# A change to a kernel

A Trainium2 kernel in Tile for eight cores. Each change is traced through the code before it is run; then its result is given, and at the end why.

## The inputs

From the reference program:

~~~python
D_MODEL = 1024
BATCH = 1
SEQ = 256
DEPTH = 1
GRID_W = 64
CTX_LEN = 256
N_HEADS = 8
N_KV_HEADS = 2
Q_PER_KV = N_HEADS // N_KV_HEADS
HEAD_DIM = 64
ATTN_WIDTH = N_HEADS * HEAD_DIM
KV_WIDTH = N_KV_HEADS * HEAD_DIM
WINDOW = 128
ATTN_BLOCK = 128
SGU_HEADS = 8
SGU_HEAD_DIM = 64
SGU_WIDTH = SGU_HEADS * SGU_HEAD_DIM
SGU_CHUNK = 128
MIX_WIDTH = ATTN_WIDTH + SGU_WIDTH
KV_START = ATTN_WIDTH
KV_END = ATTN_WIDTH + 2 * KV_WIDTH
IN_WIDTH = KV_END + 2 * SGU_WIDTH
N_EXPERTS = 32
TOP_K = 4
D_FF_EXPERT = 1024
SWIGLU_LIMIT = 7.0
SWIGLU_ALPHA = 1.702
MOE_BLOCK = 256
ROPE_THETA = 10000.0
EPS = 1e-6
N_MOD = 6
kernel_name = "hybrid_swa_sgu_moe_dit_block"
_drawn_inputs = setup_float32
def setup_float32(seed: int = 0) -> dict:
    key = jax.random.key(0)
    ks = jax.random.split(key, 27)
    f32 = jnp.float32
    def nrm(k, shape, scale):
        return jax.random.normal(k, shape, f32) * scale
    def gain(k, shape):
        return 1.0 + 0.02 * jax.random.normal(k, shape, f32)
    L = DEPTH
    return {
        "x": nrm(ks[0], (BATCH, SEQ, D_MODEL), 1.0),
        "c": nrm(ks[1], (BATCH, D_MODEL), 1.0),
        "ctx": nrm(ks[2], (BATCH, CTX_LEN, D_MODEL), 1.0),
        "c_ctx": nrm(ks[3], (D_MODEL,), 1.0),
        "w_ada": nrm(ks[4], (L, D_MODEL, N_MOD * D_MODEL), 0.5 * D_MODEL ** -0.5),
        "b_ada": nrm(ks[5], (L, N_MOD * D_MODEL), 0.02),
        "g_pre_mix": gain(ks[6], (L, D_MODEL)),
        "g_post_mix": gain(ks[7], (L, D_MODEL)),
        "g_pre_ffn": gain(ks[8], (L, D_MODEL)),
        "g_post_ffn": gain(ks[9], (L, D_MODEL)),
        "w_in": nrm(ks[10], (L, D_MODEL, IN_WIDTH), D_MODEL ** -0.5),
        "b_in": nrm(ks[11], (L, IN_WIDTH), 0.02),
        "attn_sink": nrm(ks[12], (L, N_HEADS), 0.5),
        "sgu_ln_g": gain(ks[13], (L, SGU_WIDTH)),
        "sgu_ln_b": nrm(ks[14], (L, SGU_WIDTH), 0.02),
        "sgu_w": nrm(ks[15], (L, SGU_HEADS, SGU_CHUNK, SGU_CHUNK), SGU_CHUNK ** -0.5),
        "sgu_b": gain(ks[16], (L, SGU_HEADS, SGU_CHUNK)),
        "g_attn_out": gain(ks[17], (L, ATTN_WIDTH)),
        "g_sgu_out": gain(ks[18], (L, SGU_WIDTH)),
        "w_out": nrm(ks[19], (L, MIX_WIDTH, D_MODEL), MIX_WIDTH ** -0.5),
        "b_out": nrm(ks[20], (L, D_MODEL), 0.02),
        "w_router": nrm(ks[21], (L, D_MODEL, N_EXPERTS), D_MODEL ** -0.5),
        "b_router": nrm(ks[22], (L, N_EXPERTS), 0.01),
        "w_gate_up": nrm(ks[23], (L, N_EXPERTS, D_MODEL, 2 * D_FF_EXPERT), D_MODEL ** -0.5),
        "b_gate_up": nrm(ks[24], (L, N_EXPERTS, 2 * D_FF_EXPERT), 0.02),
        "w_down": nrm(ks[25], (L, N_EXPERTS, D_FF_EXPERT, D_MODEL), D_FF_EXPERT ** -0.5),
        "b_down": nrm(ks[26], (L, N_EXPERTS, D_MODEL), 0.02),
    }
def setup_float32(seed=0):
    import zlib
    import numpy as np
    out = dict(_drawn_inputs(seed))
    spreads = {}
    factors = {'g_pre_mix': 3.45,
     'g_post_mix': 3.133,
     'g_post_ffn': 8.0,
     'attn_sink': 8.0,
     'sgu_ln_g': 5.034,
     'sgu_ln_b': 4.182,
     'sgu_b': 8.0,
     'g_attn_out': 6.46,
     'g_sgu_out': 4.519,
     'b_out': 4.286,
     'b_router': 3.298,
     'b_gate_up': 8.0,
     'b_down': 8.0}
    for name, (base, spread) in spreads.items():
        noise = np.random.default_rng([zlib.crc32(name.encode()), seed]).standard_normal(out[name].shape)
        drawn = base * np.exp(spread * noise) if base else spread * noise
        out[name] = jnp.asarray(drawn.astype(out[name].dtype))
    for name, factor in factors.items():
        out[name] = (out[name] * factor).astype(out[name].dtype)
    return out
def setup_inputs():
    return {k: jnp.asarray(v).astype(jnp.bfloat16) for k, v in setup_float32(0).items()}
~~~

## The kernel

This version passes the check below. Parts that the changes do not touch are left out, as marked.

~~~python
import numpy as np
import ml_dtypes
from contextlib import ExitStack
import concourse.bass as bass
import concourse.tile as tile
from concourse import mybir
BF = mybir.dt.bfloat16
F32 = mybir.dt.float32
F32R = mybir.dt.float32r
ACT = mybir.ActivationFunctionType
ALU = mybir.AluOpType
AX = mybir.AxisListType
ET = mybir.EngineType
PSUM = bass.MemoryType.PSUM
GROUPS = [list(range(8))]
ALL8 = ("core_a", "core_b", "hbm")
EPS = 1e-6
C = 128
CS = 96
NW = 14
NPRE = 29
def input_shard_spec():
    return {
        "sgu_w": (None, ALL8, None, None),
        "sgu_b": (None, ALL8, None),
        "sgu_ln_g": (None, ALL8),
        "sgu_ln_b": (None, ALL8),
        "attn_sink": (None, ALL8),
        "w_gate_up": (None, ALL8, None, None),
        "b_gate_up": (None, ALL8, None),
        "w_down": (None, ALL8, None, None),
        "b_down": (None, ALL8, None),
    }
def f32_consts():
    n = np.arange(256)
    inv = (10000.0 ** (-np.arange(16, dtype=np.float32) / 16)).astype(np.float32)
    ar = (n // 64).astype(np.float32)[:, None] * inv
    ac = (n % 64).astype(np.float32)[:, None] * inv
    cos = np.concatenate([np.cos(ar), np.cos(ar), np.cos(ac), np.cos(ac)], 1)
    sin = np.concatenate([-np.sin(ar), np.sin(ar), -np.sin(ac), np.sin(ac)], 1)
    tab = np.stack([cos, sin], 0).astype(np.float32)
    keys = np.zeros((4, 128, 2, 64), np.float32)
    keys[:, 0:64, 0] = 1
    keys[:, 64:128] = tab.reshape(2, 4, 64, 64).transpose(1, 2, 0, 3)
    return tab.reshape(2, 2, 128, 64).transpose(2, 0, 1, 3).reshape(128, 256).copy(), keys.reshape(4, 128, 128)
def row_consts():
    r = np.zeros((32, 8 * 128 + 256 + 5), np.float32)
    for a in range(4):
        for half in range(2):
            for j in range(4):
                c = 128 * (2 * a + half) + 32 * j
                r[8 * a + 2 * j + half, c:c + 32] = 1
    r[0:4, 1024:1088] = [[1], [0], [1], [0]]
    r[0:4, 1088:1152] = [[0], [1], [0], [1]]
    r[0:4, 1152:1280] = [[0], [1], [0], [1]]
    r[16:24, 1280] = 1
    r[:, 1281:1285] = np.arange(32)[:, None] % 4 == np.arange(4)[None, :]
    return r[:, 0:1024].astype(ml_dtypes.bfloat16), r[:, 1024:].copy()
def bf_consts():
    p = np.arange(128)
    m0 = np.where(p[None, :] > p[:, None], -1e30, 0.0)
    m1 = np.where(p[None, :] < p[:, None], -1e30, 0.0)
    lstrict = (p[:, None] < p[None, :]).astype(np.float32)
    iota = np.broadcast_to(p[None, :], (128, 128))
    sel32 = (p[:, None] % 32 == p[None, :] % 32).astype(np.float32)
    bsel = np.zeros((128, 128))
    for j in range(4):
        bsel[j, 32 * j:32 * j + 32] = 1
    return np.concatenate([m0, m1, lstrict, iota, sel32, bsel], 1).astype(ml_dtypes.bfloat16)
def kernel(tc, ins, outs):
    nc = tc.nc
    out = outs[0]
    V, S, G, T = nc.vector, nc.scalar, nc.gpsimd, nc.tensor
    pid = nc.partition_id()
    fcq, fck = f32_consts()
    fc_d = nc.inline_tensor(fcq, name="f32_consts")
    fk_d = nc.inline_tensor(fck, name="key_consts")
    rsb, rsf = row_consts()
    rs_d = nc.inline_tensor(rsb, name="row_sel")
    rc_d = nc.inline_tensor(rsf, name="row_consts")
    bc_d = nc.inline_tensor(bf_consts(), name="bf_consts")
    with ExitStack() as es:
        cp = es.enter_context(tc.tile_pool(name="cp", bufs=1))
        wp = es.enter_context(tc.tile_pool(name="wp", bufs=1))
        es.enter_context(tc.manual_schedule(engines={ET.PE, ET.DVE, ET.Activation, ET.SP}))
        def wunit(name, dt=BF):
            return wp.tile([128, 4096 if dt is BF else 2048], dt, tag="w", bufs=NW, name=name)
        def W(shape, dt, name):
            return cp.tile(shape, dt, name=name)
        warm = W([128, 1], F32, "warm")
        V.memset(warm[:], 0.0)
        crow = W([16, 128], BF, "crow")
        nc.scalar.dma_start(crow[0:8, :], ins["c_ctx"][:].rearrange("(k p) -> k p", p=128))
        nc.scalar.dma_start(crow[8:16, :], ins["c"][0, :].rearrange("(k p) -> k p", p=128))
        S.activation(warm[:], warm[:], ACT.Tanh)
        wa_src = ins["w_ada"][0].rearrange("(k p) n -> p k n", p=128)
        wadaA = wunit("wadaA")[:, 0:2048].rearrange("p (k n) -> p k n", k=8)
        winst = []
        def wload(dst, src, depth=4, after=None):
            i = nc.sync.dma_start(dst, src)
            deps = [winst[-depth]] if len(winst) >= depth else []
            for d in deps + ([after] if after is not None else []):
                tc.add_manual_dep(i.ins, d.ins.name,
                                  mybir.DependencyInfo(mybir.DependencyClass.Sync, mybir.DependencyReason.DATA),
                                  reason="bound the loads in flight")
            winst.append(i)
        for m in range(2):
            wload(wadaA[:, 4 * m:4 * m + 4, :], wa_src[:, 4 * m:4 * m + 4, bass.ds(pid * 256, 256)], depth=3)
        kvh = pid // 4
        quarter = pid % 4
        xin = wunit("xin")[:].rearrange("p (t d) -> p t d", t=4)
        nc.sync.dma_start(xin[0:64, 2, :], ins["ctx"][0, bass.ds(quarter * 64, 64), :])
        nc.sync.dma_start(xin[64:128, 2, :], ins["x"][0, bass.ds(quarter * 64, 64), :])
        badar = W([1, 768], BF, "badar")
        nc.scalar.dma_start(badar[:, 0:256], ins["b_ada"][:, bass.ds(pid * 256, 256)])
        nc.scalar.dma_start(badar[:, 256:768], ins["b_ada"][:, bass.ds(2048 + pid * 512, 512)])
        vrow = W([1, 161], BF, "vrow")
        brow = W([1, 320], BF, "brow")
        bfull = W([1, 1792], BF, "bfull")
        nc.scalar.dma_start(bfull[:], ins["b_in"][:])
        rc = W([32, 261], F32, "rc")
        msel = W([32, 8, 128], BF, "msel")
        wsg = W([128, 128], BF, "wsg")
        rowsB = W([81, 128], BF, "rowsB")
        nc.scalar.dma_start(rowsB[0:8, :], ins["g_pre_mix"][0].rearrange("(q p) -> q p", p=128))
        win = wunit("win")[:, 0:2560].rearrange("p (k n) -> p k n", k=8)
        w_in = ins["w_in"][0].rearrange("(k p) n -> p k n", p=128)
        offs = [512 + kvh * 64, 640 + kvh * 64, pid * 64, 768 + pid * 64, 1280 + pid * 64]
        def load_win(i):
            wload(win[:, :, 64 * i:64 * i + 64], w_in[:, :, bass.ds(offs[i], 64)], depth=5)
        wload(xin[:, 0:2, :], ins["x"][0].rearrange("(t p) d -> p t d", p=128), depth=3)
        for dst, src in ((wsg[:], ins["sgu_w"][0, 0]), (rowsB[8:16, 0:64], ins["g_attn_out"][0].rearrange("(h c) -> h c", c=64)),
                         (rowsB[8:16, 64:128], ins["g_sgu_out"][0].rearrange("(h c) -> h c", c=64)), (rowsB[80:81, :], ins["sgu_b"][0]),
                         (rowsB[16:80, :], ins["b_gate_up"][0].rearrange("e (c p) -> (e c) p", p=128))):
            nc.sync.dma_start(dst, src)
        for i in range(5):
            load_win(i)
            if i == 1:
                nc.sync.dma_start(rc[:], rc_d[:])
        rope = W([128, 2, 2, 64], F32, "rope")
        ropek = W([128, 2, 64], F32, "ropek")
        nc.sync.dma_start(ropek[:], fk_d[bass.ds(quarter, 1), :, :].rearrange("o p (a n) -> p (o a) n", a=2))
        nc.sync.dma_start(rope[:], fc_d[:].rearrange("p (a t n) -> p a t n", a=2, t=2))
        bcst = W([128, 768], BF, "bcst")
        nc.sync.dma_start(bcst[:], bc_d[:])
        wadaB = wunit("wadaB")[:].rearrange("p (k n) -> p k n", k=8)
        nc.sync.dma_start(msel[:], rs_d[:].rearrange("p (a n) -> p a n", a=8))
        for m in range(4):
            wload(wadaB[:, 2 * m:2 * m + 2, :], wa_src[:, 2 * m:2 * m + 2, bass.ds(2048 + pid * 512, 512)], depth=5)
        mask = [bcst[:, 0:128], bcst[:, 128:256]]
        lstrict, iota, sel32b, bsel = (bcst[:, 128 * i:128 * i + 128] for i in (2, 3, 4, 5))
        identb = W([128, 128], BF, "identb")
        G.memset(identb[:], 1.0)
        G.affine_select(identb[:], identb[:], pattern=[[-1, 128]], compare_op=ALU.is_equal, fill=0.0, base=0, channel_multiplier=1)
        onesb = W([128, 512], BF, "onesb")
        V.memset(onesb[:], 1.0)
        hi4 = W([1, 4], BF, "hi4")
        V.memset(hi4[:], 0.0)
        V.memset(hi4[:, 0:2], 1.0)
        mh = W([128, 4], F32, "mh")
        V.memset(mh[:], -0.5)
        grow = W([32, 128], BF, "grow")
        V.memset(grow[:], 1.0)
        def gl_(dst, src):
            nc.gpsimd.dma_start(dst, src)
# ... lines 166 to 172 left out
        gall_ = W([128, 2, 32], BF, "gall_")
        kall_ = W([128, 2, 32], BF, "kall_")
        colB = W([128, 81], F32, "colB")
        sel32 = W([128, 128], F32, "sel32")
# ... lines 177 to 195 left out
        pp = pes.enter_context(tc.tile_pool(name="pp", bufs=1))
        def P_(shape, dt, name):
            return pp.tile(shape, dt, name=name)
# ... lines 199 to 213 left out
        with tc.tile_pool(name="psA", bufs=1, space=PSUM) as ps:
            def small(name, dt=F32, n=512):
                return ps.tile([128, n], dt, tag="s", bufs=1, name=name)
            pdum = ps.tile([128, 512], F32, name="pdum")
            def keep_warm(n):
                for _ in range(n):
                    T.matmul(pdum[:], onesb[:, 0:128], onesb[:], start=True, stop=True)
            keep_warm(5)
            V.tensor_copy(identf[:], identb[:])
# ... lines 223 to 236 left out
            with tc.collective(replica_groups=GROUPS, shared_outs=[mA_[:]], sems=1) as cc:
                (recv,) = cc.sems
                T.matmul(pmA[0:4, 0:256], hi4[:], badar[:, 0:256], start=True, stop=False)
                for k in range(8):
                    T.matmul(pmA[0:4, 0:256], cl[:, k, :], wadaA[:, k, :], start=False, stop=k == 7)
                V.tensor_copy(msA[:], pmA[0:4, 0:256])
                cc.remote_dma_broadcast_einops(mA_[:], msA[:], remote_sem=recv, repeat="R m (a f) -> S (R a) m f", sizes={"a": 2})
                cc.wait_inc(recv, 16, acquire=[mA_[:]])
            pq = [ps.tile([128, 512], F32, name=f"pq{t}") for t in range(2)]
# ... lines 246 to 251 left out
            def xtrans(ts, name):
                pt = ps.tile([128, 2048], BF, tag="x", bufs=2, name=name)
                for i, t in enumerate(ts):
                    for k in range(8):
                        o = 1024 * i + 128 * k
                        T.transpose(pt[:, o:o + 128], xin[:, t, 128 * k:128 * k + 128], identb[:])
                return pt[:].rearrange("p (t k n) -> p t k n", t=2, k=8)
            def xsq(t):
                S.activation(sq[:], xin[:, t, :], ACT.Square, accum_out=ss[:, t:t + 1])
# ... lines 261 to 272 left out
            def small_load(dst, src):
                i = nc.gpsimd.dma_start(dst, src)
                tc.add_manual_dep(i.ins, mSi.ins.name,
                                  mybir.DependencyInfo(mybir.DependencyClass.Sync, mybir.DependencyReason.DATA),
                                  reason="behind the first exchange")
# ... lines 278 to 285 left out
            S.copy(wsT[:], pw[:, 0:128])
            T.matmul(pq[1][:, 256:417], onesb[0:1, 0:128], vrow[:], start=True, stop=True)
            V.tensor_scalar(rst[:, 0:3], ss[:, 0:3], 1.0 / 1024, EPS, op0=ALU.mult, op1=ALU.add)
            G.tensor_tensor(rstd[:, 0:3], rst[:, 0:3], mh[:, 0:3], op=ALU.pow)
# ... lines 290 to 303 left out
            def w_hi(k):
                S.mul(wx[:, 0, k, :], win[:, k, 128:320], aS[:, 1, k:k + 1])
            def w_lo(k):
                V.scalar_tensor_tensor(wx[:, 1, k, :], win[:, k, 128:320], aS[:, 1, k:k + 1], wx[:, 0, k, :], op0=ALU.mult, op1=ALU.subtract)
            def tk_mul(q):
                V.tensor_tensor(tk[:, 4 * q:4 * q + 4, :].rearrange("p k (m n) -> p k m n", m=2),
                                ptk[:, 0, 4 * q:4 * q + 4, :].rearrange("p k (m n) -> p k m n", m=2),
                                aS[:, :, 4 * q:4 * q + 4].rearrange("p m k -> p k m").unsqueeze(3).to_broadcast([128, 4, 2, 64]), op=ALU.mult)
            def tk_hi(q):
                S.copy(hk[:, 0, 4 * q:4 * q + 4, :], tk[:, 4 * q:4 * q + 4, :])
            def tk_lo(q):
                V.tensor_sub(hk[:, 1, 4 * q:4 * q + 4, :], tk[:, 4 * q:4 * q + 4, :], hk[:, 0, 4 * q:4 * q + 4, :])
            def shift(o, n, sel):
                pc4 = small("pc4")
                for kk in range(8):
                    T.matmul(pc4[0:4, 0:n], sh4[:, kk, :], win[:, kk, o:o + n], start=kk == 0, stop=kk == 7)
                S.copy(c4[:, o:o + n], pc4[0:4, 0:n])
            def shift_b(o, n, sel):
                pcb = small("pcb")
                T.matmul(pcb[:, 0:n], sel, c4[:, o:o + n], start=True, stop=False)
                T.matmul(pcb[:, 0:n], onesb[0:1, 0:128], brow[:, o:o + n], start=False, stop=True)
                S.copy(cbx[:, o:o + n], pcb[:, 0:n])
            tk_mul(0)
# ... lines 327 to 336 left out
            pkv = ps.tile([128, 1024], F32, tag="x", bufs=2, name="pkv")
            for k in range(4):
                T.matmul(pkv[:, 0:128], hk[:, 0, k, :], win[:, k, 0:128], start=k == 0, stop=False)
            shift_b(0, 128, cselk)
            tk_lo(0)
            for k in range(4, 8):
                T.matmul(pkv[:, 0:128], hk[:, 0, k, :], win[:, k, 0:128], start=False, stop=False)
            w_hi(2)
            shift_b(128, 192, cselx)
# ... lines 346 to 348 left out
            for k in range(8):
                T.matmul(pkv[:, 0:128], hk[:, 1, k, :], win[:, k, 0:128], start=False, stop=k == 7)
            w_lo(0)
            w_lo(1)
            w_lo(2)
            def proj(k):
                for t in range(2):
                    for v in range(2):
                        T.matmul(pq[t][:, 0:192], xTb[:, k, 128 * t:128 * t + 128], wx[:, v, k, :],
                                 start=k == 0 and v == 0, stop=k == 7 and v == 1)
# ... lines 359 to 379 left out
            for t in range(2):
                S.mul(uvp[:, t, :], pq[t][:, 64:192], rstd[:, t:t + 1])
        def expert_units(e, us=None, ds_=None):
            old, us, ds_, pc_ = (us, ds_), us or [], ds_ or [], []
            for i, c0 in enumerate((0, 1024, 512, 1536)):
# ... lines 385 to 410 left out
        with tc.tile_pool(name="ps", bufs=1, space=PSUM) as ps:
            def bank(name, dt=F32, n=512):
                return ps.tile([128, n], dt, tag="b", bufs=7, name=name)
            pdum = ps.tile([128, 512], F32, name="pdumb")
            COS, SIN = rope[:, 0], rope[:, 1]
# ... lines 416 to 432 left out
            def mod_mm(ks):
                for k in ks:
                    if k == 0:
                        T.matmul(pmB[0:4, :], hi4[:], badar[:, 256:768], start=True, stop=False)
                    T.matmul(pmB[0:4, :], cl[:, k, :], wadaB[:, k, :], start=False, stop=k == 7)
            pqT = bank("pqT")
            pkT = bank("pkT")
# ... lines 440 to 466 left out
            with tc.collective(replica_groups=GROUPS, shared_outs=[sall[:], mB_[:], orecv[:]], sems=3) as cc:
# ... lines 468 to 474 left out
                PT = [P_([128, 2, 512], BF, f"PT{n}") for n in range(2)]
                den = P_([128, 4], F32, "den")
                def scores(n):
                    T.matmul(pss[n][:], qT[:, 128 * n:128 * n + 128], kT[:], start=True, stop=False)
                    b = 2 - 2 * n
                    T.matmul(pss[n][:].rearrange("p (r z s) -> p r z s", r=4, z=2)[:, b:b + 2, 1, :], identb[:],
                             mask[n].rearrange("p (r s) -> p r s", r=2), start=False, stop=True)
                def smax(n):
                    V.tensor_reduce(mx[:, n:n + 1], pss[n][:], axis=AX.X, op=ALU.max)
                    V.tensor_scalar(nm[:, n:n + 1], mx[:, n:n + 1], -0.125, nsink[:], op0=ALU.mult, op1=ALU.min)
                    S.activation(Pm[n][:], pss[n][:], ACT.Exp, bias=nm[:, n:n + 1], scale=0.125, accum_out=den[:, n:n + 1])
# ... lines 486 to 499 left out
                BO = P_([128, 512], F32, "BO")
# ... lines 501 to 506 left out
                def early_consts():
                    pbo = bank("pbo")
                    T.matmul(pbo[:, 0:256], bsel[0:4, :], borow[:], start=True, stop=True)
                    for j in range(4):
                        T.matmul(pbo[32 * j:32 * j + 32, 256:512], identb[0:32, 0:32], xown[:, 256 * j:256 * j + 256], start=True, stop=True, tile_position=(0, 32 * j))
                    return pbo
                for j in range(4):
# ... lines 514 to 527 left out
                psa = bank("psa")
                T.matmul(psa[:, 0:4], sall[:], sel4, start=True, stop=True)
                mv = P_([128, 4], F32, "mv")
                m2 = P_([128, 2], F32, "m2")
# ... lines 532 to 539 left out
                def pv(n):
                    for j in range(4):
                        for v in range(2):
                            T.matmul(po[n][:, 0:64], PT[n][:, 0, 128 * j:128 * j + 128], vhl[:, j, v, :], start=j == 0 and v == 0, stop=False)
                    if n == 1:
                        keep_warm(3)
                    for j in range(4):
                        T.matmul(po[n][:, 0:64], PT[n][:, 1, 128 * j:128 * j + 128], vhl[:, j, 0, :], start=False, stop=j == 3)
                V.tensor_sub(PT[1][:, 1, :], ppt[1][:], PT[1][:, 0, :])
                pv(0)
# ... lines 550 to 558 left out
                pmx = bank("pmx")
                T.matmul(pmx[:, 0:128], wsT[:], vn[:].rearrange("p t c -> p (t c)"), start=True, stop=True)
                V.scalar_tensor_tensor(osend[:, :, 64:128], pmx[:, 0:128].rearrange("p (t c) -> p t c", t=2), colB[:, 80:81], gu,
                                       op0=ALU.add, op1=ALU.mult)
# ... lines 563 to 582 left out
                def modrow(a):
                    for hf in range(2):
                        o = 256 * (a % 2) + 128 * hf
                        for v in range(2):
                            T.matmul(pmod[a // 2][:, o:o + 128], msel[:, 2 * a + hf, :], modh[:, v, :], start=v == 0, stop=v == 1)
                keep_warm(3)
                cc.wait_inc(sem_o, 16, acquire=[orecv[:]])
            gcat = colB[:, 8:16]
            pon = bank("pon")
            for h in range(8):
                T.transpose(pon[:, 32 * h:32 * h + 32], orecv[:, h, :], identf[0:32, 0:32])
            so = P_([32, 2], F32, "so")
            jk2 = sq[0:32, 0:512].rearrange("p (h c) -> p h c", h=8)
            jk3 = sq[0:32, 512:1024].rearrange("p (h c) -> p h c", h=8)
            S.activation(jk2, orecv[:, :, 0:64], ACT.Square, accum_out=so[:, 0:1])
            onT = P_([128, 8, 32], F32, "onT")
            onh = P_([128, 8, 32], BF, "onh")
            onl = P_([128, 8, 32], BF, "onl")
            V.tensor_tensor(onT[:], pon[:, 0:256].rearrange("p (h t) -> p h t", h=8), gcat.unsqueeze(2).to_broadcast([128, 8, 32]), op=ALU.mult)
            V.tensor_copy(onh[:], onT[:])
            V.tensor_sub(onl[:], onT[:], onh[:])
            V.scalar_tensor_tensor(jk3, orecv[:, :, 64:128], 1.0, orecv[:, :, 64:128], op0=ALU.mult, op1=ALU.mult, accum_out=so[:, 1:2])
            pmix = [bank("pmixa"), bank("pmixs")]
            pso = bank("pso")
            def mixmm(hl, w):
                for h in range(8):
                    for q in range(2):
                        for j in range(4):
                            T.matmul(pmix[q][32 * j:32 * j + 32, 0:256], w[64 * q:64 * q + 64, h, :],
                                     wov[h // 4][64 * q:64 * q + 64, h % 4, 256 * j:256 * j + 256],
                                     start=(h == 0 and hl == 0), stop=(h == 7 and hl == 1), tile_position=(64 * q, 32 * j))
            keep_warm(3)
            mixmm(0, onh)
            T.matmul(pso[:, 0:2], sel32[0:32, :], so[:], start=True, stop=True)
            sob = P_([128, 2], F32, "sob")
            V.tensor_scalar(sob[:], pso[:, 0:2], 1.0 / 512, EPS, op0=ALU.mult, op1=ALU.add)
            ro = P_([128, 2], F32, "ro")
            G.tensor_tensor(ro[:], sob[:], mh[:, 0:2], op=ALU.pow)
            mixmm(1, onl)
            modrow(0)
            modrow(1)
            S.copy(A1[:], pmod[0][:, 0:256])
            S.copy(SH2[:], pmod[0][:, 256:512])
            for i in range(16):
                w = s2h if i < 8 else s2l
                T.matmul(pcl[0:32, 0:32], w[:, i % 8, :], wrt[:, i % 8, :], start=i == 0, stop=i == 15)
            mix = P_([128, 256], F32, "mix")
            V.scalar_tensor_tensor(mix[:], pmix[0][:, 0:256], ro[:, 0:1], BO[:, 0:256], op0=ALU.mult, op1=ALU.add)
            V.scalar_tensor_tensor(mix[:], pmix[1][:, 0:256], ro[:, 1:2], mix[:], op0=ALU.mult, op1=ALU.add)
            sqj = P_([128, 256], F32, "sqj")
            def sumsq(src, name):
                s1 = P_([128, 1], F32, name + "s")
                S.activation(sqj[:], src[:], ACT.Square, accum_out=s1[:])
                pr = bank(name + "p")
                return s1, pr
            def rnorm(s1, pr, name):
                T.matmul(pr[:, 0:1], sel32[:], s1[:], start=True, stop=True)
                s2 = P_([128, 1], F32, name + "m")
                V.tensor_scalar(s2[:], pr[:, 0:1], 1.0 / 1024, EPS, op0=ALU.mult, op1=ALU.add)
                r = P_([128, 1], F32, name + "r")
                G.tensor_tensor(r[:], s2[:], mh[:, 0:1], op=ALU.pow)
                return r
            mA = P_([128, 256], F32, "mA")
            s1, pr = sumsq(mix, "n1")
            V.tensor_mul(mA[:], mix[:], A1[:])
            r1 = rnorm(s1, pr, "n1")
            modrow(2)
            modrow(3)
            S.copy(SC2[:], pmod[1][:, 0:256])
            S.copy(A2[:], pmod[1][:, 256:512])
            V.scalar_tensor_tensor(xmid[:], mA[:], r1[:], BO[:, 256:512], op0=ALU.mult, op1=ALU.add)
            xS = P_([128, 256], F32, "xS")
            phT = bank("phT")
            hTh = P_([128, 2, 128], BF, "hTh")
            hTl = P_([128, 2, 128], BF, "hTl")
            phv = phT[:, 0:256].rearrange("p (h t) -> p h t", h=2)
            s1, pr = sumsq(xmid, "n2")
            V.tensor_mul(xS[:], xmid[:], SC2[:])
            keep_warm(3)
            r2 = rnorm(s1, pr, "n2")
            for h in range(2):
                T.transpose(phT[:, 128 * h:128 * h + 128], xS[:, 128 * h:128 * h + 128], identf[:])
            keep_warm(2)
            S.copy(hTh[:], phv)
            cbl = P_([32, 32], F32, "cbl")
            V.tensor_add(cbl[:], pcl[0:32, 0:32], vb[0:32, 129:161])
            h2b = P_([128, 256], BF, "h2b")
            V.tensor_sub(hTl[:], phv, hTh[:])
            plg = bank("plg")
            for i, w in enumerate((hTh, hTl)):
                for j in range(4):
                    for h in range(2):
                        T.matmul(plg[0:32, 0:32], w[:, h, 32 * j:32 * j + 32], wrt[:, 2 * j + h, :],
                                 start=i + j + h == 0, stop=i == 1 and j == 3 and h == 1)
            gsend = P_([32, 32], BF, "gsend")
            ksend = P_([32, 32], BF, "ksend")
            lg = P_([32, 32], F32, "lg")
            v8 = P_([32, 8], F32, "v8")
            nv = P_([32, 1], F32, "nv")
            ex = P_([32, 32], F32, "ex")
            gm = P_([32, 32], F32, "gm")
            gs = P_([32, 1], F32, "gs")
            with tc.collective(replica_groups=GROUPS, shared_outs=[hall[:], gall_[:], kall_[:]], sems=3) as cc:
                recv, recg, reck = cc.sems
                h2i = V.scalar_tensor_tensor(h2b[:], xS[:], r2[:], SH2[:], op0=ALU.mult, op1=ALU.add)
                def send_h2(j):
                    cc.remote_dma_broadcast_einops(hall[:, :, 256 * j:256 * j + 256], h2b[32 * j:32 * j + 32, :], remote_sem=recv,
                                                   repeat="R (t i) f -> S (R i) t f", sizes={"t": 2})
                send_h2(0)
                send_h2(1)
                V.scalar_tensor_tensor(lg[:], plg[0:32, 0:32], r2[0:32, :], cbl[:], op0=ALU.mult, op1=ALU.add)
                V.max(v8[:], lg[:])
                V.tensor_scalar(ksend[:], lg[:], v8[:, 3:4], None, op0=ALU.is_ge)
                cc.remote_dma_broadcast_einops(kall_[:], ksend[:], remote_sem=reck, repeat="R (t i) f -> S (R i) t f", sizes={"t": 2})
                send_h2(2)
                send_h2(3)
                V.tensor_scalar_mul(nv[:], v8[:, 0:1], -1.0)
                S.activation(ex[:], lg[:], ACT.Exp, bias=nv[:])
                V.scalar_tensor_tensor(gm[:], lg[:], v8[:, 3:4], ex[:], op0=ALU.is_ge, op1=ALU.mult, accum_out=gs[:])
                V.reciprocal(gs[:], gs[:])
                gsi = V.tensor_scalar_mul(gsend[:], gm[:], gs[:])
                cc.remote_dma_broadcast_einops(gall_[:], gsend[:], remote_sem=recg, repeat="R (t i) f -> S (R i) t f", sizes={"t": 2})
                keep_warm(12)
                cc.wait_inc(reck, 16, acquire=[kall_[:]])
                cc.wait_inc(recv, 64, acquire=[hall[:]])
                cc.wait_inc(recg, 16, acquire=[gall_[:]])
        def wrest(a, b):
            for i in range(a, b):
                wload(*pieces[i], after=gsi if i == NPRE else None)
        wrest(NPRE, 4 * NW)
        pes.close()
        with tc.tile_pool(name="mp", bufs=1) as mp, \
                tc.tile_pool(name="py", bufs=1, space=PSUM) as py, \
                tc.tile_pool(name="pw", bufs=1, space=PSUM) as pw_:
            def bank(name, dt=F32, n=512, tag="g"):
                return pw_.tile([128, n], dt, tag=tag, bufs=2, name=name)
            def M_(shape, dt, name, bufs=1):
                return mp.tile(shape, dt, name=name, bufs=bufs)
            y = [[py.tile([128, 512], F32, name=f"y{t}{h}") for h in range(2)] for t in range(2)]
            go = M_([128, 2, 4], F32, "go")
            goh = M_([128, 2, 4], F32, "goh")
            mk = M_([128, 2, 4], BF, "mk")
            gob = M_([128, 2, 4], BF, "gob")
            off_ = M_([128, 2, 4], F32, "off_")
            V.tensor_copy(mk[:], kall_[:, :, bass.ds(pid * 4, 4)])
            pp0 = bank("pos", tag="d")
            T.matmul(pp0[:, 0:4], lstrict, mk[:, 0, :], start=True, stop=True)
            T.matmul(pp0[:, 4:8], onesb[:, 0:128], mk[:, 0, :], start=True, stop=False)
            T.matmul(pp0[:, 4:8], lstrict, mk[:, 1, :], start=False, stop=True)
            T.matmul(pp0[:, 8:12], onesb[:, 0:128], mk[:, 0, :], start=True, stop=False)
            T.matmul(pp0[:, 8:12], onesb[:, 0:128], mk[:, 1, :], start=False, stop=True)
            V.tensor_scalar(off_[:], mk[:], -1024.0, 1024.0, op0=ALU.mult, op1=ALU.add)
            pos = M_([128, 2, 4], F32, "pos")
            V.tensor_add(pos[:], pp0[:, 0:8].rearrange("p (t e) -> p t e", t=2), off_[:])
            oh = M_([128, 2, 4, C], BF, "oh")
            og = M_([128, 2, 4, C], BF, "og")
            cmax = M_([1, 1], F32, "cmax")
            cf = M_([1, 8], F32, "cf")
            c2 = M_([1, 2], F32, "c2")
            cnt = M_([1, 1], mybir.dt.int32, "cnt")
            def onehot(e):
                for t in range(2):
                    V.tensor_scalar(oh[:, t, e, :], iota, pos[:, t, e:e + 1], None, op0=ALU.is_equal)
            def gather(ohe, c):
                xg = M_([128, 8, C], BF, "xg", 2)
                for q in range(2):
                    pxg = bank("pxg")
                    for k in range(4):
                        kk = 4 * q + k
                        for t in range(2):
                            T.matmul(pxg[:, c * k:c * k + c], hall[:, t, 128 * kk:128 * kk + 128], ohe[:, t, 0:c], start=t == 0, stop=t == 1)
                    (V.tensor_copy if q == 0 else S.copy)(xg[:, 4 * q:4 * q + 4, 0:c], pxg[:, 0:4 * c].rearrange("p (k n) -> p k n", k=4))
                return xg
            onehot(0)
            def warm_pe(n):
                for _ in range(n):
                    T.matmul(y[1][1][:], onesb[:, 0:128], onesb[:], start=True, stop=True)
            warm_pe(2)
            xg = gather(oh[:, :, 0, :], C)
            V.tensor_copy(go[:], gall_[:, :, bass.ds(pid * 4, 4)])
            V.tensor_scalar_mul(goh[:], go[:], 0.5)
            V.tensor_copy(gob[:], go[:])
            onehot(1)
            V.tensor_scalar(cf[:, 0:4], pp0[0:1, 8:12], float(C), None, op0=ALU.is_gt)
            V.tensor_scalar(cf[:, 5:8], pp0[0:1, 9:12], float(CS), None, op0=ALU.is_gt)
            V.tensor_copy(cf[:, 4:5], cf[:, 0:1])
            V.tensor_reduce(c2[:], cf[:].rearrange("p (a b) -> p a b", a=2), axis=AX.X, op=ALU.max)
            V.tensor_reduce(cmax[:], c2[:], axis=AX.X, op=ALU.add)
            V.tensor_copy(cnt[:], cmax[:])
            for e in range(4):
                for t in range(2):
                    G.tensor_scalar(og[:, t, e, :], iota, pos[:, t, e:e + 1], goh[:, t, e:e + 1], op0=ALU.is_equal, op1=ALU.mult)
            gT = M_([4, 256], BF, "gT")
            def gu_mm(pt, w, xg, c):
                for f in range(4):
                    for k in range(8):
                        T.matmul(pt[:, c * f:c * f + c], w[:, k, 128 * f:128 * f + 128], xg[:, k, 0:c], start=k == 0, stop=k == 7)
            def gate(e, ug, xg, half, c):
                pg = bank("pg")
                gu_mm(pg, ug[2 * half], xg, c)
                gc = M_([128, 4, C], F32, "gc", 2)[:, :, 0:c]
                th = M_([128, 4, C], F32, "th", 2)[:, :, 0:c]
                bc = 16 + 16 * e + 4 * half
                for p in (0, 2):
                    for f in (p, p + 1):
                        V.tensor_scalar(gc[:, f, :], pg[:, c * f:c * f + c], colB[:, bc + f:bc + f + 1], 7.0, op0=ALU.add, op1=ALU.min)
                    S.activation(th[:, p:p + 2, :], gc[:, p:p + 2, :], ACT.Tanh, scale=0.851)
                return gc, th
            def up(e, ug, xg, act, half, c, gt):
                gc, th = gt
                pu = bank("pu")
                gu_mm(pu, ug[2 * half + 1], xg, c)
                uc = M_([128, 4, C], F32, "uc", 2)[:, :, 0:c]
                bc = 24 + 16 * e + 4 * half
                for p in (0, 2):
                    for f in (p, p + 1):
                        S.activation(uc[:, f, :], pu[:, c * f:c * f + c], ACT.Identity, bias=colB[:, bc + f:bc + f + 1])
                    u_, g_, t_ = uc[:, p:p + 2, :], gc[:, p:p + 2, :], th[:, p:p + 2, :]
                    V.tensor_scalar(u_, u_, 7.0, -7.0, op0=ALU.min, op1=ALU.max)
                    V.scalar_tensor_tensor(g_, u_, 1.0, g_, op0=ALU.add, op1=ALU.mult)
                    V.scalar_tensor_tensor(act[:, 4 * half + p:4 * half + p + 2, 0:c], t_, 1.0, g_, op0=ALU.add, op1=ALU.mult)
            def down(pd, ud, act, half, c, rows=False):
                fs = range(4 * half, 4 * half + 4)
                for h, f in ([(h, f) for f in fs for h in range(2)] if rows else [(h, f) for h in range(2) for f in fs]):
                    T.matmul(pd[h][0:c, :], act[:, f, 0:c], ud[half][:, f % 4, 512 * h:512 * h + 512], start=f == 0, stop=f == 7)
            def evac(pd, c):
                ys = M_([128, 1024], BF, "ys", 2)
                V.tensor_copy(ys[0:c, 0:512], pd[0][0:c, :])
                S.copy(ys[0:c, 512:1024], pd[1][0:c, :])
                return ys
            def banks_d():
                return [bank("pd0", tag="d"), bank("pd1", tag="d")]
            def slots_T(oge):
                st_ = M_([128, 256], BF, "sT", 2)
                pt = bank("psT", BF, 1024, "d")
                for t in range(2):
                    T.transpose(pt[:, 128 * t:128 * t + 128], oge[:, t, :], identb[:])
                S.copy(st_[:], pt[:, 0:256])
                return st_
            def combine(st_, ys, c, last=False):
                for h in range(2):
                    for t in range(2):
                        T.matmul(y[t][h][:], st_[0:c, 128 * t:128 * t + 128], ys[0:c, 512 * h:512 * h + 512], start=False, stop=last)
            def new_act():
                return M_([128, 8, C], BF, "act", 2)
            act = new_act()
            warm_pe(2)
            gt = gate(0, wgu[0], xg, 0, C)
            up(0, wgu[0], xg, act, 0, C, gt)
            onehot(2)
            onehot(3)
            pgt = bank("pgt", BF, 1024, "d")
            for t in range(2):
                T.transpose(pgt[0:4, 128 * t:128 * t + 128], gob[:, t, :], identb[:])
            S.copy(gT[:], pgt[0:4, 0:256])
            st_ = slots_T(og[:, :, 0, :])
            gt = gate(0, wgu[0], xg, 1, C)
            up(0, wgu[0], xg, act, 1, C, gt)
            for t in range(2):
                for h in range(2):
                    T.matmul(y[t][h][:], gT[:, 128 * t:128 * t + 128], bdn[:, 512 * h:512 * h + 512], start=True, stop=False)
            pd = banks_d()
            down(pd, wdn[0], act, 0, C)
            xg = gather(oh[:, :, 1, :], C)
            down(pd, wdn[0], act, 1, C)
            ys = evac(pd, C)
            wrest(4 * NW, 80)
            most = nc.values_load(cnt[0:1, 0:1], min_val=0, max_val=2)
            def rest(xg, ys, st_, c, more):
                act = new_act()
                gt = gate(1, wgu[1], xg, 0, c)
                combine(st_, ys, C)
                for e in (1, 2, 3):
                    up(e, wgu[e], xg, act, 0, c, gt)
                    st_ = slots_T(og[:, :, e, :])
                    gt = gate(e, wgu[e], xg, 1, c)
                    up(e, wgu[e], xg, act, 1, c, gt)
                    if e == 1:
                        for p_ in pieces[80:]:
                            nc.sync.dma_start(*p_)
                    pd = banks_d()
                    down(pd, wdn[e], act, 0, c, e == 3)
                    if e < 3:
                        xg = gather(oh[:, :, e + 1, :], c)
                    down(pd, wdn[e], act, 1, c, e == 3)
                    ys = evac(pd, c)
                    if e < 3:
                        act = new_act()
                        gt = gate(e + 1, wgu[e + 1], xg, 0, c)
                    combine(st_, ys, c, e == 3 and not more)
                if more:
                    for e in range(4):
                        ug, ud, pc_ = expert_units(e, wgu[2], wdn[2])
                        for p_ in pc_:
                            nc.sync.dma_start(*p_)
                        oh2 = M_([128, 2, C], BF, "oh2")
                        og2 = M_([128, 2, C], BF, "og2")
                        for t in range(2):
                            V.tensor_scalar(oh2[:, t, :], iota, float(C), pos[:, t, e:e + 1], op0=ALU.add, op1=ALU.is_equal)
                            V.tensor_scalar_mul(og2[:, t, :], oh2[:, t, :], goh[:, t, e:e + 1])
                        xg = gather(oh2, C)
                        act = new_act()
                        for h in range(2):
                            up(e, ug, xg, act, h, C, gate(e, ug, xg, h, C))
                        st_ = slots_T(og2)
                        pd = banks_d()
                        down(pd, ud, act, 0, C)
                        down(pd, ud, act, 1, C)
                        combine(st_, evac(pd, C), C, last=e == 3)
                pf = bank("pf")
                yb = [M_([128, 2, 512], BF, f"yb{h}") for h in range(2)]
                yr = [M_([32, 8, 512], BF, f"yr{h}") for h in range(2)]
                with tc.collective(replica_groups=GROUPS, shared_outs=[yr[0][:], yr[1][:]], sems=2) as cc:
                    for h in range(2):
                        for t in range(2):
                            (V.tensor_copy if t == 0 else S.copy)(yb[h][:, t, :], y[t][h][:])
                        cc.remote_dma_broadcast_einops(yr[h][:], yb[h][:], remote_sem=cc.sems[h], rearrange="R (S i) t f -> S (t i) R f")
                    pdm = bank("pdm")
                    for _ in range(8):
                        T.matmul(pdm[:], onesb[:, 0:128], onesb[:], start=True, stop=True)
                    for h in range(2):
                        cc.wait_inc(cc.sems[h], 16, acquire=[yr[h][:]])
                        for r in range(8):
                            for j in range(2):
                                jj = 2 * h + j
                                T.matmul(pf[32 * jj:32 * jj + 32, 0:256], identb[0:32, 0:32], yr[h][:, r, 256 * j:256 * j + 256], start=r == 0, stop=r == 7, tile_position=(0, 32 * jj))
                s1 = M_([128, 1], F32, "s1")
                sqf = M_([128, 256], F32, "sqf")
                S.activation(sqf[:], pf[:, 0:256], ACT.Square, accum_out=s1[:])
                fA = M_([128, 256], F32, "fA")
                pr = bank("prf")
                T.matmul(pr[:, 0:1], sel32[:], s1[:], start=True, stop=True)
                V.tensor_mul(fA[:], pf[:, 0:256], A2[:])
                s2 = M_([128, 1], F32, "s2")
# ... lines 917 to 922 left out
                with tc.collective(replica_groups=GROUPS, shared_outs=[o[:] for o in oall], sems=4) as cc:
# ... lines 924 to 927 left out
                    for j in range(4):
                        cc.wait_inc(cc.sems[j], 16, acquire=[oall[j][:]])
                        nc.sync.dma_start(ov[:, :, 256 * j:256 * j + 256], oall[j][:])
            with tc.If(most > 0, preferred_fallthrough_block=False) as cmp:
                with tc.If(most > 1, preferred_fallthrough_block=False) as cmp2:
                    rest(xg, ys, st_, C, True)
                with cmp2.Else():
                    rest(xg, ys, st_, C, False)
            with cmp.Else():
                rest(xg, ys, st_, CS, False)
~~~

## The check

Each version is built for the chip and then run in the instruction-level simulator with its race detector on. The run must end, and the outputs must be finite and agree with the reference within bounds. A version can fail by a data race, a semaphore race, a deadlock, NaN or inf, wrong values, a read of memory that it has not written, or a refusal by the build. The simulator fills memory that was never written with NaN and refuses most reads of bytes that still belong to an earlier tile. Tile gives a tile its slot at its first write; tiles of one tag take their slots in the order in which the code first writes them, while other ready work may be reordered; a deadlock over slots is found when the kernel is built. The race detector takes semaphore waits and drains, with what follows from them, as order. Queue order serves between TensorE's matmuls and transposes, except in the row-tile case below; on another engine it does not order a compute instruction's write after an earlier compute instruction's read, whatever the distance. It also counts as data races, when nothing orders them, two engines on one PSUM bank and 32-partition quadrant, reads included; two matmuls from different row tiles of one tiling mode into one bank and quadrant; and two Pool instructions in which different Q7 cores both read or both write the same 16 partitions, the cores being counted from each operand's start partition. A wait on an engine's compute instruction covers its earlier compute instructions. Most reads of SBUF or PSUM bytes last written under another tensor's name are refused, padding included.

## Change 1, to the kernel above

~~~diff
--- before.py
+++ after.py
@@ -16,7 +16,7 @@
 ALL8 = ("core_a", "core_b", "hbm")
 EPS = 1e-6
 C = 128
-CS = 96
+CS = 64
 NW = 14
 NPRE = 29
 def input_shard_spec():
@@ -729,15 +729,15 @@
             T.matmul(pp0[:, 0:4], lstrict, mk[:, 0, :], start=True, stop=True)
             T.matmul(pp0[:, 4:8], onesb[:, 0:128], mk[:, 0, :], start=True, stop=False)
             T.matmul(pp0[:, 4:8], lstrict, mk[:, 1, :], start=False, stop=True)
-            T.matmul(pp0[:, 8:12], onesb[:, 0:128], mk[:, 0, :], start=True, stop=False)
-            T.matmul(pp0[:, 8:12], onesb[:, 0:128], mk[:, 1, :], start=False, stop=True)
+            for t in range(2):
+                T.matmul(pp0[0:1, 8:40], onesb[:, 0:1], kall_[:, t, :], start=t == 0, stop=t == 1)
             V.tensor_scalar(off_[:], mk[:], -1024.0, 1024.0, op0=ALU.mult, op1=ALU.add)
             pos = M_([128, 2, 4], F32, "pos")
             V.tensor_add(pos[:], pp0[:, 0:8].rearrange("p (t e) -> p t e", t=2), off_[:])
             oh = M_([128, 2, 4, C], BF, "oh")
             og = M_([128, 2, 4, C], BF, "og")
             cmax = M_([1, 1], F32, "cmax")
-            cf = M_([1, 8], F32, "cf")
+            cf = M_([1, 64], F32, "cf")
             c2 = M_([1, 2], F32, "c2")
             cnt = M_([1, 1], mybir.dt.int32, "cnt")
             def onehot(e):
@@ -763,9 +763,11 @@
             V.tensor_scalar_mul(goh[:], go[:], 0.5)
             V.tensor_copy(gob[:], go[:])
             onehot(1)
-            V.tensor_scalar(cf[:, 0:4], pp0[0:1, 8:12], float(C), None, op0=ALU.is_gt)
-            V.tensor_scalar(cf[:, 5:8], pp0[0:1, 9:12], float(CS), None, op0=ALU.is_gt)
-            V.tensor_copy(cf[:, 4:5], cf[:, 0:1])
+            pcnt = pp0[0:1, 8:40].rearrange("p (r e) -> p r e", e=4)
+            V.tensor_scalar(cf[:, 0:32], pp0[0:1, 8:40], float(C), None, op0=ALU.is_gt)
+            cf2 = cf[:, 32:64].rearrange("p (r e) -> p r e", e=4)
+            V.tensor_copy(cf2[:, :, 0], cf[:, 0:32].rearrange("p (r e) -> p r e", e=4)[:, :, 0])
+            V.tensor_scalar(cf2[:, :, 1:4], pcnt[:, :, 1:4], float(CS), None, op0=ALU.is_gt)
             V.tensor_reduce(c2[:], cf[:].rearrange("p (a b) -> p a b", a=2), axis=AX.X, op=ALU.max)
             V.tensor_reduce(cmax[:], c2[:], axis=AX.X, op=ALU.add)
             V.tensor_copy(cnt[:], cmax[:])
~~~

### Trace

1. Hunks, in order.
 - `CS = 64`: changes the `c` that the last `rest(xg, ys, st_, CS, False)` uses, and the threshold `float(CS)`.
 - Count matmuls: they now take `onesb[:, 0:1]` and `kall_[:, t, :]` and write `pp0[0:1, 8:40]`, in the bank of tag "d", in place of `pp0[:, 8:12]`.
 - `cf` grows from [1, 8] to [1, 64] F32.
 - Threshold block: `pcnt` and `cf2` are views, with three Vector instructions filling `cf`. The reduces into `c2`, `cmax` and `cnt` keep their lines.

2. Count matmul, operands. The stationary operand is [128, 1] bf16, the moving operand [128, 32] bf16, the output [1, 32] fp32 in columns 8 to 39. `bank` gives 512 fp32 columns, so one bank holds it. The contraction is over 128 tokens, with t = 0 as `start=True, stop=False` and t = 1 as `start=False, stop=True`. The result at partition 0, column 8 + g, is the number of tokens that chose expert g. This agrees with `mk`, taken from `kall_[:, :, bass.ds(pid * 4, 4)]`: expert 4r + e belongs to core r.

3. Does the new `start` spoil the columns 0 to 7? The Trainium skill's PSUM page says that a first matmul clears bits, not data, over the bank and the quadrants written. Here that is quadrant 0 only. The groups on 0:4 and 4:8 have ended by then and nobody accumulates on them again. At t = 0 the 32 columns are overwritten and their bits set; t = 1 finds them set and adds. The sums are whole numbers up to 256, exact in fp32.

4. Does TensorE now read `kall_` before the exchange lands? The earlier read went through Vector into `mk`. `kall_` is acquired by `cc.wait_inc(reck, 16, acquire=[kall_[:]])`, before the collective closes. `hall` is acquired in the same way and TensorE reads it directly in `gather`, so the tracked dependency reaches TensorE. The matmul on `mk[:, 0, :]` ahead of it also waits for Vector's read of `kall_`. `kall_` has a slot in `cp` of its own, and no later writer of it is printed.

5. PSUM bank neighbours. Before: five matmuls on `pp0`, then Vector's `tensor_add` on columns 0:8. Now there are also five full matmuls in all with two for the count, and the same `tensor_add` follows. Could Vector read columns 0:8 while a count matmul writes column 8 onward of the same quadrant? Tile serializes same-bank pairs of two engines within a tensor, and both count matmuls stand ahead in the code. The count in that first sentence needs correcting: three matmuls for positions plus two for counts make five, the same as before. All have K = 128, so no second row tile appears.

6. Threshold block by hand. `cf[:, 0:32]` takes count > 128 for all 32 experts. `cf2` covers 32:64 as [1, 8, 4].
 - `cf2[:, :, 0]` is [1, 8] with step 4, copied from elements 0, 4, ..., 28 of the first half: expert 0 of each core against 128.
 - `cf2[:, :, 1:4]` is [1, 8, 3], from `pcnt[:, :, 1:4]`, columns 9 to 11, 13 to 15, ..., 37 to 39: count > 64.
 - Elements 32, 36, ..., 60 come from the copy and the others from the scalar instruction, 8 + 24 = 32. No element of `cf` is left unwritten when `cf[:]` is reduced.

 Each instruction has one PSUM or one SBUF input on partition 0, with fp32 output in SBUF, which Vector may do. The read of `cf[:, 0:32]` after its write, on one engine, needs a semaphore, which Tile generates.

7. Reduction. `"p (a b) -> p a b"` with a = 2 gives b = 32; the max over X is [1, 2]. An expert over 128 sets c2[0], and also c2[1], since it is over 64 or copied. So `cmax` is 0, 1 or 2 and fits `max_val=2`. It is now the same number on every core, so all eight take the same branch and meet the same collectives.

8. Is `c = 64` sound where `most` is 0? Then every expert 0 has at most 128 tokens, and experts 1 to 3 at most 64. Expert 0 was computed with C before `rest`, and `combine(st_, ys, C)` uses 128 rows. For e = 1, `xg` came from `gather(..., C)` and `gu_mm` reads its columns 0:64, all written. Slots 64 to 127 hold no token. For e = 2 and e = 3, `gather(..., 64)` writes `xg[:, :, 0:64]` and only those are read. `pt[:, c * f:c * f + c]` ends at 256.

9. Partial tiles: does any line read the unwritten half? `act` is written at 0:c and read at `act[:, f, 0:c]`. `pd[h][0:64, :]` is written from M = 64 and `evac` reads `pd[0][0:c, :]` and `pd[1][0:c, :]`. `ys[0:64]` is written and `combine` reads `ys[0:c, ...]` and `st_[0:c, ...]`, `st_` being full. `gc`, `th` and `uc` are sliced at 0:c before any use. Everything read lies inside what was written.

10. `combine` with K = 64 now runs on a 64-row tile where 96 rows took the whole array. Into `y[t][h]` go K = 4 (`gT`), K = 128 (expert 0), then K = 64 three times, in the CS branch. Is that two row tiles of one mode? The three K = 64 matmuls all start at partition 0, one row tile. Sizes 4, 128 and 64 belong to different modes and all start at row 0. The printed `pmA` group already accumulates K = 1 and then K = 128 into one bank, and `T.matmul(y[t][h][:], gT...)` precedes K = 128 in the same way. The rule names different row tiles of one tiling mode, which does not occur here. The accumulate flags of `combine` are `start=False` throughout, with the last e = 3 as stop.

11. If `most` is 1 or 2 on this data, the other branches run with C = 128, their lines unchanged. With 2, a core without overflow finds `oh2` and `og2` zero, so `xg` is zero, `ys` is finite and the contribution is zero. `expert_units` is partly left out; its fetches are not judged.

12. Slots of tag "d". `pos` is first, `pgt` second, `psT` third, which waits for the last read of `pp0`. Those reads are on Vector, behind `onehot(1)` and before the first `gate`, and need only the matmuls already issued. No cycle closes. `cf` grows by 224 bytes per partition; the whole sum cannot be formed from the printed lines, and the growth is small.

13. Weighing. No fault was found. The riskiest new access is the K = 64 accumulation into the `y` banks after K = 128, closed by `st_[0:c, ...]` and `ys[0:c, ...]`, which always start at row 0. Next is the completeness of `cf`, closed by `cf2[:, :, 0]` and `cf2[:, :, 1:4]`. The forecast is that the version passes.

Verdict before the run: it passes the check (chance of passing: 87 in 100).

### Result

The version passed the check.

## Why change 1 passed

A near version deadlocked:

~~~text
concourse.bass_interp.DeadlockException: Deadlock detected!
 Core 2 deadlocked waiting for Sem132 (DMAHOSTGEN3_88), sem=64 is_ge 80 in instruction I-8450
 Core 2 deadlocked waiting for Sem123 (PE_88), sem=1753 is_ge 1793 in instruction I-3858
~~~

From that version to this one:

~~~diff
--- before.py
+++ after.py
@@ -730,6 +730,6 @@
             T.matmul(pp0[:, 4:8], onesb[:, 0:128], mk[:, 0, :], start=True, stop=False)
             T.matmul(pp0[:, 4:8], lstrict, mk[:, 1, :], start=False, stop=True)
-            T.matmul(pp0[:, 8:12], onesb[:, 0:128], mk[:, 0, :], start=True, stop=False)
-            T.matmul(pp0[:, 8:12], onesb[:, 0:128], mk[:, 1, :], start=False, stop=True)
+            for t in range(2):
+                T.matmul(pp0[0:1, 8:40], onesb[:, 0:1], kall_[:, t, :], start=t == 0, stop=t == 1)
             V.tensor_scalar(off_[:], mk[:], -1024.0, 1024.0, op0=ALU.mult, op1=ALU.add)
             pos = M_([128, 2, 4], F32, "pos")
@@ -738,5 +738,5 @@
             og = M_([128, 2, 4, C], BF, "og")
             cmax = M_([1, 1], F32, "cmax")
-            cf = M_([1, 8], F32, "cf")
+            cf = M_([1, 64], F32, "cf")
             c2 = M_([1, 2], F32, "c2")
             cnt = M_([1, 1], mybir.dt.int32, "cnt")
@@ -764,7 +764,9 @@
             V.tensor_copy(gob[:], go[:])
             onehot(1)
-            V.tensor_scalar(cf[:, 0:4], pp0[0:1, 8:12], float(C), None, op0=ALU.is_gt)
-            V.tensor_scalar(cf[:, 5:8], pp0[0:1, 9:12], float(CS), None, op0=ALU.is_gt)
-            V.tensor_copy(cf[:, 4:5], cf[:, 0:1])
+            pcnt = pp0[0:1, 8:40].rearrange("p (r e) -> p r e", e=4)
+            V.tensor_scalar(cf[:, 0:32], pp0[0:1, 8:40], float(C), None, op0=ALU.is_gt)
+            cf2 = cf[:, 32:64].rearrange("p (r e) -> p r e", e=4)
+            V.tensor_copy(cf2[:, :, 0], cf[:, 0:32].rearrange("p (r e) -> p r e", e=4)[:, :, 0])
+            V.tensor_scalar(cf2[:, :, 1:4], pcnt[:, :, 1:4], float(CS), None, op0=ALU.is_gt)
             V.tensor_reduce(c2[:], cf[:].rearrange("p (a b) -> p a b", a=2), axis=AX.X, op=ALU.max)
             V.tensor_reduce(cmax[:], c2[:], axis=AX.X, op=ALU.add)
~~~

The change could most easily have broken at the branch. Inside `rest` stand collectives whose sends come from all eight cores, and the arms differ: `rest(xg, ys, st_, CS, False)`, `C, False` and `C, True`. Each arm is its own code with its own sends, and `cc.wait_inc` only declares a count: the later readers of `yr` and `oall` inside an arm wait for that arm's count, so the cores must agree on `most`. What keeps this right is `T.matmul(pp0[0:1, 8:40], onesb[:, 0:1], kall_[:, t, :], ...)`: it counts all 32 experts from `kall_`, which every core holds alike. `cf2[:, :, 0]` and `cf2[:, :, 1:4]` then fill the second half, so `cmax` is one number everywhere.

The near version differs only there. It counts `mk`, a core's own four experts (`pp0[:, 8:12]`), with the lower `CS = 64`. Cores whose expert 0 stays within 128 and whose experts 1 to 3 stay within 64 then take another arm than the rest. Core 2 is left at `sem=64 is_ge 80`, short by 16; this and its other wait, `PE_88` at 1753 of 1793, are likely consequences. Which cores took which arm is not printed. With 96 the passing kernel had the same local decision; likely no core's choice differed on this data (no count is printed).

On a chip. No chip run of this version is shown, and a pass in the simulator leaves that open.

The trace in hindsight. The forecast was right. Step 7 decided it: `cmax` "is now the same number on every core, so all eight take the same branch and meet the same collectives". The near version's deadlock bears this out. The trace's matmul numbers, `cf` fill (8 + 24 = 32) and slices recount correctly.

Step 5 is false only in saying that its first count "needs correcting": five was right, and three plus two is the same five.

Step 10 counts per `y` bank, and its three K = 64 matmuls are right: in the `CS` arm, e = 1, 2, 3 each run two h by two t, twelve in all, three per bank.

Step 11 leaves `expert_units` unjudged, on left-out lines. The pass does not settle the doubt over K = 64 in the `y` banks. If the near version's cores disagreed, some count passed a threshold, so here `most` is above 0 on every core and the `CS` arm, with steps 8 to 10, was built but not run.

To carry over. When a change lowers a threshold that picks a runtime branch holding collectives, check that the deciding value is computed from data every core holds alike, not from the core's own experts.
